# A change to a kernel

A Trainium2 kernel in raw Bass. Each change is traced through the code before it is run; then its result is given, and at the end why.

## The inputs

From the reference program:

~~~python
D_MODEL = 1024
BATCH = 1
SEQ = 256
DEPTH = 2
HEAD_DIM = 64
A_HEADS = 8
B_HEADS = 4
C_HEADS = 4
A_WIDTH = A_HEADS * HEAD_DIM
B_WIDTH = B_HEADS * HEAD_DIM
C_WIDTH = C_HEADS * HEAD_DIM
MIX_WIDTH = A_WIDTH + B_WIDTH + C_WIDTH
MOBA_BLOCK = 256
MOBA_TOPK = 3
MOBA_QCHUNK = 128
RET_CHUNK = 256
MLSTM_CHUNK = 128
PAD_MULT = 256
CONV_K = 4
RMS_EPS = 1e-6
HEAD_NORM_EPS = 1e-5
ROPE_BASE = 10000.0
SPLIT_SIZES = [A_WIDTH] * 4 + [B_WIDTH] * 4 + [C_WIDTH] * 5 + [C_HEADS, C_HEADS]
N_IN = sum(SPLIT_SIZES)
DEPTH_2 = 1
GRID_W = 64
D_MIX = D_MODEL
N_Q_HEADS = 8
N_KV_HEADS = 2
GQA_GROUP = N_Q_HEADS // N_KV_HEADS
ATTN_W = N_Q_HEADS * HEAD_DIM
KV_W = N_KV_HEADS * HEAD_DIM
LRU_W = D_MIX - ATTN_W
LRU_BLOCKS = 8
LRU_BW = LRU_W // LRU_BLOCKS
LRU_C = 8.0
CONV_W = 4
CONV_PAD_L = 2
ROPE_THETA = 10000.0
ROPE_HALF = HEAD_DIM // 2
Q_BLOCK = 128
N_EXPERTS = 32
TOP_K = 4
D_FF = D_MODEL
SWIGLU_ALPHA = 1.702
SWIGLU_LIMIT = 7.0
MOE_BLOCK = 256
NORM_EPS = 1e-5
def setup_inputs(seed=0):
    out = dict(first_inputs(seed))
    for name, value in second_inputs(seed + 1).items():
        if name != "x":
            out[name + "_2"] = value
    return out
def setup_inputs(seed=0):
    import zlib
    import numpy as np
    out = dict(_drawn_inputs(seed))
    spreads = {}
    factors = {'b_gate_2': 8.0, 'b_up_2': 24.172, 'b_down_2': 8.0}
    for name, (base, spread) in spreads.items():
        noise = np.random.default_rng([zlib.crc32(name.encode()), seed]).standard_normal(out[name].shape)
        drawn = base * np.exp(spread * noise) if base else spread * noise
        out[name] = __import__('jax').numpy.asarray(drawn.astype(out[name].dtype))
    for name, factor in factors.items():
        out[name] = (out[name] * factor).astype(out[name].dtype)
    return out
~~~

## The kernel

This version passes the check below. Parts that the changes do not touch are left out, as marked.

~~~python
from contextlib import ExitStack
import numpy as np
import concourse.bass as bass
from concourse import mybir
F32 = mybir.dt.float32
I32 = mybir.dt.int32
U32 = mybir.dt.uint32
ALU = mybir.AluOpType
ACT = mybir.ActivationFunctionType
AX = mybir.AxisListType.X
P = 128
D = 1024
S = 256
# ... lines 14 to 16 left out
DEPTH = 2
# ... lines 18 to 23 left out
T = 32
Q = P // T
QD = D // Q
SLOTS = 6
# ... lines 28 to 34 left out
LAYER_TURNS = 12
# ... lines 36 to 38 left out
DOWN_LOADS = [("w_down_2", h) for h in range(2)]
EXPERT_TURNS = len(GATE_UP_LOADS) + len(DOWN_LOADS)
TR_L, PJ_L, SC_L = 16, 18, 23
# ... lines 42 to 54 stand in the diff
HIDDEN = 2 * (S // T) - 1
RING = 9
RING_EXPERTS = 3
# ... lines 58 to 68 left out
COL2 = {k: DEPTH * N_ROWS1 + v for k, v in
        {"norm1": 0, "conv_w": 8, "conv_b": 24, "ba": 28, "bi": 36, "lam": 44, "attn_g": 52, "lru_g": 56, "norm2": 60}.items()}
N_ROWS = DEPTH * N_ROWS1 + 68
N_ROW_LOADS, N_PARAM_LOADS = 3, 9 + 6
def spots_of_ranks():
# ... lines 74 to 79 left out
    for light, at in enumerate(inner + [pairs - 1, 0]):
# ... lines 81 to 143 left out
def build(nc, ins, out):
    consts_at = ins["consts_at"]
    ctx = ExitStack()
    with ctx:
# ... lines 148 to 207 left out
        s1, s2 = four(flat2(agT))[:, :, 0:P], four(flat2(agT))[:, :, P:S]
        s3, s4 = four(flat2(vgB))[:, :, 0:P], four(flat2(vgB))[:, :, P:S]
        u4 = mem3[:, 0:S]
        products_of = {1: rawC[:, :, 3:3 + S]}
        def corner(g, i, j):
            if g == 4:
                return eC[:, i, 0:S].rearrange("p (h d) -> p h d", d=HD) if j else vC[:, i, :, 0:HD]
            return products_of[g][:, 2 * j:2 * j + 2, P * i:P * (i + 1)]
        def chunks_of(b, g=1):
            return b[:, 0:S].rearrange("p (c s) -> p c s", c=4 if g == 4 else 2)
        def weights_of(g, k, n):
            w = ring[:, g % SLOTS, :].rearrange("p (k n) -> p k n", n=512)
# ... lines 220 to 225 stand in the diff
        gel = four(xn_flat[:, 0:4 * S])
        lru_w = mem5[:, 0:2048].rearrange("p (u n) -> p u n", u=16)
# ... lines 228 to 237 left out
        def score_banks(pair):
            return PJ[0:2] if pair == 1 else SC
        SCORES_ARG, ONE_MINUS_ARG = (5, 6, 8, 9), (7, 10)
        EXP_RES, ROOT_RES, SQUARE_RES = (5, 6, 7, 8), (9, 10), (11, 12)
        def lam(i):
            return small[:, 136 + 8 * i:144 + 8 * i]
# ... lines 244 to 308 left out
        bank = [ctx.enter_context(nc.psum_tensor(f"bank{i}", [P, 512], F32)) for i in range(8)]
        PJ, TR, SC = bank[0:4], bank[4:6], bank[6:8]
# ... lines 311 to 320 left out
        w_in_slot = [sem(f"w_in_slot{i}") for i in range(SLOTS + 2)]
# ... lines 322 to 328 left out
        tr_ready, tr_used = sem("tr_ready"), sem("tr_used")
        pj_ready, pj_used = sem("pj_ready"), sem("pj_used")
        sc_ready, sc_used = sem("sc_ready"), sem("sc_used")
        sums_ready, product_ready = sem("sums_ready"), sem("product_ready")
        kept, folded, mixed = sem("kept"), sem("folded"), sem("mixed")
# ... lines 334 to 397 left out
        in_loads = [len([t for t in range(LAYER_TURNS - 1) if t % SLOTS == s]) for s in range(SLOTS)]
        slot_base = [DEPTH * n + 1 for n in in_loads]
        @block.sync
        def _(sp):
            sp.dma_start(x[:, 0, 0:512], ins["x"][0, 0:P, 0:512]).then_inc(x_in[0], 16)
            sp.dma_start(const[:, 0:2 * P], ins["consts"][:, 0:2 * P]).then_inc(ident_in, 16)
            def load(slot, dst, src):
                sp.dma_start(dst, src).then_inc(w_in_slot[slot], 16)
# ... lines 406 to 408 left out
            def slot_free(turn, l):
                if turn >= SLOTS:
                    sp.wait_ge(pj_ready, l * PJ_L + (PJ_0 + 2 * (turn - SLOTS + 1)))
                elif turn in (3, 4):
                    sp.wait_ge(out_ready, l * OUT_L + (OUT_0 - 4 + turn))
                else:
                    sp.wait_ge(pj_ready, l * PJ_L + [1, 3, 5, 0, 0, 1][turn])
                sp.sem_inc(load_begun, 1)
            for l in range(DEPTH):
                w_in, w_out = ins["w_in"][l], ins["w_out"][l]
                for turn in range(LAYER_TURNS - 1):
# ... lines 420 to 426 left out
                    if l == 0 and turn == 3:
                        for dst, src in param_loads:
                            sp.dma_start(dst, src).then_inc(params_in, 16)
# ... lines 430 to 455 left out
            def free_before_experts(n):
                if n < 4:
                    sp.wait_ge(pj_ready, PJ_0 + DEPTH * PJ_L + [4, 4, 6, 16][n])
# ... lines 459 to 462 left out
                elif n == 16:
                    sp.wait_ge(tr_ready, DEPTH * TR_L + TURNS2)
# ... lines 465 to 469 left out
            for n in EARLY_TURNS:
                if n == 9:
                    sp.wait_ge(y2_ready, 2)
                    for q in range(Q):
                        for dst, name in ((pair_gate_bias, "b_gate_2"), (pair_up_bias, "b_up_2")):
                            src = ins[name][0, 0, 512 * (q % 2):512 * (q % 2 + 1)]
                            sp.dma_start(dst[quarter[q], :], src.partition_broadcast(T)).then_inc(pair_bias_in, 16)
                free_before_experts(n)
                sp.sem_inc(load_begun, 1)
                e, at = load_of(n)
                load_turn(slice(FIRST_EXPERTS - 1, FIRST_EXPERTS) if e else slice(0, 1), at, n)
            def reload(one, first_n, turns):
                through, expert = {}, {}
                for n in range(first_n, first_n + turns):
# ... lines 484 to 496 left out
                    sp.sem_inc(load_begun, 1)
# ... lines 498 to 517 left out
        def _(pool):
            def load(dst, src, s):
                pool.dma_start(dst, src).then_inc(s, 16)
# ... lines 521 to 551 left out
            for n, sq in enumerate((sqA, sqL)):
# ... lines 553 to 575 left out
        def _(act):
# ... lines 577 to 579 left out
            for dst, src in row_loads:
                act.dma_start(dst, src).then_inc(rows_in, 16)
# ... lines 582 to 587 left out
            for l in range(DEPTH):
                def unit(u):
                    act.wait_ge(pj_ready, l * PJ_L + (PJ_0 + u + 1))
                    return PJ[u % 4]
                def used(i):
                    i.then_inc(pj_used, 1)
# ... lines 594 to 597 left out
                def softmax_exp(pair):
                    arg(5 + pair)
                    for h in (2 * pair, 2 * pair + 1):
                        for j, (a, b) in enumerate(((0, P), (P, CAUSAL))):
# ... lines 602 to 611 left out
                    act.wait_ge(x_ready, 2 * l + c + 1)
                    half_square(x, c, 1, xn, 64).then_inc(sq_ready, 1)
                for c in range(TC):
# ... lines 615 to 631 stand in the diff
                result(A(rw[:, 5, :], rw[:, 4, :], ACT.Ln))
                for c in range(2):
                    b = unit(4 + c)
                    used(A(qkA[:, 2 * c:2 * c + 2, :], b[:, :].rearrange("p (c s) -> p c s", c=2), ACT.Copy, scale=SCALE))
# ... lines 636 to 639 left out
                result(A(rw[:, 1, :], rw[:, 2, :], ACT.Exp, scale=-1.0))
                for h in range(C_HEADS):
                    act.dma_start(wC[:, h, 0:S], rw[h:h + 1, 8, :].unsqueeze(1).to_broadcast([1, P, S])).then_inc(row_spread, 16)
# ... lines 643 to 650 stand in the diff
                for pair in range(2):
                    act.wait_ge(wC_ready, l * C_HEADS + 2 * (pair + 1))
                    w = wC[:, 2 * pair:2 * pair + 2, :]
                    result(A(w, w, ACT.Exp, scale=-1.0))
                softmax_exp(0)
                for c in range(TC):
                    b = unit(10 + c)
                    used(A(vA[:, c, :], b[:, :], ACT.Copy))
                softmax_exp(1)
                act.wait_ge(qkC_ready, l + 1)
                for c in range(2):
                    b = unit(12 + c)[:, :].rearrange("p (c s) -> p c s", c=2)
                    A(agT[:, 2 * c:2 * c + 2, :], b, ACT.Copy)
# ... lines 664 to 666 left out
                for c in range(2):
                    b = unit(14 + c)[:, :].rearrange("p (c s) -> p c s", c=2)
                    A(rawB[:, 2 * c:2 * c + 2, :], b, ACT.Copy)
                    for r in range(0, P, HD):
                        top, bottom = slice(r, r + HD // 2), slice(r + HD // 2, r + HD)
                        A(swapB[top, 2 * c:2 * c + 2, :], b[bottom, :, :], ACT.Copy)
                        i = A(swapB[bottom, 2 * c:2 * c + 2, :], b[top, :, :], ACT.Copy)
                    i.then_inc(swapped_ready, 1)
                    act.wait_ge(swapped_ready, 2 * l + c + 1)
                    act.sem_inc(pj_used, 1)
                softmax_exp(3)
                for c in range(TC):
                    b = unit(16 + c)
                    A(vgB[:, c, :], b[:, :], ACT.Copy)
                    used(A(eB[:, c, :], b[:, 256:512], ACT.Tanh, scale=0.5))
            n_arg = [DEPTH * ARG_L]
            def arg2():
                n_arg[0] += 1
                act.wait_ge(act_arg, n_arg[0])
            def unit2(u):
                act.wait_ge(pj_ready, DEPTH * PJ_L + PJ_0 + u + 1)
                return PJ[u % 4]
            def used2(i):
                i.then_inc(pj_used, 1)
# ... lines 691 to 700 left out
            act.wait_ge(lru_w_zero, 1)
            for g, name in enumerate(("lru_wa_2", "lru_wi_2")):
                for d in range(2):
# ... lines 704 to 709 stand in the diff
            A(lam(3), lam(2), ACT.Ln).then_inc(act_res, 1)
            for c in range(TC):
# ... lines 712 to 720 stand in the diff
                        b[:, :].rearrange("p (g j d) -> p g j d", g=2, d=HD), ACT.Copy))
            for d in range(2):
                for g in range(2):
                    for h in range(2):
                        b = unit2(6 + 4 * d + 2 * g + h)
# ... lines 726 to 729 left out
                        used2(i)
# ... lines 731 to 744 left out
            for d in range(2):
                arg2()
# ... lines 747 to 752 left out
            for c in range(2):
                b = unit2(14 + c)
                used2(A(gel[:, 2 * c:2 * c + 2, :], b[:, :].rearrange("p (c s) -> p c s", c=2), ACT.Gelu_apprx_tanh))
# ... lines 756 to 761 left out
            for n, (dst, src) in enumerate(((sqA, ao), (sqL, gate[0][0]))):
                act.wait_ge(act_arg, DEPTH * ARG_L + 11 + n)
                A(dst[:, :, :], src[:, :, :], ACT.Square).then_inc(act_res, 1)
            n_arg[0] = DEPTH * ARG_L + 12
            act.wait_ge(roww_in, 32)
            for q in range(Q):
                w2 = roww[quarter[q], :].rearrange("k (h p b c) -> k h b p c", h=2, b=2, c=2)[:, q // 2, q % 2, :, :]
                A(w2q[quarter[q], :].rearrange("k (p c) -> k p c", c=2), w2, ACT.Copy).then_inc(w2q_ready, 1)
            for c in range(TC):
# ... lines 771 to 773 left out
                if c == 0:
                    act.wait_ge(rows0_turned, 1)
                    A(hT[:, 0:4, 0:P], PJ[0][:, :].rearrange("p (k s) -> p k s", k=4), ACT.Copy).then_inc(hT0_ready, 1)
            A(expL[:, 0, 0:1], ones[:, 0:1], ACT.Exp).then_inc(exp_ready, 1)
            act.wait_ge(pow_res, DEPTH * POW_L + 5)
            for c in range(TC):
                i = A(xn[:, c, :], x[:, c, :], ACT.Copy, scale=small[:, 32 + c:33 + c])
            i.then_inc(xn_ready, 1)
            act.wait_ge(exp_ready, 1)
            arg2()
# ... lines 784 to 786 left out
            act.sem_inc(ex["ht_out"], 1 + PAIR)
            turns = DEPTH * TR_L + 26
            act.wait_ge(tr_ready, turns)
            A(gatesT, TR[turns % 2][0:E, 0:S], ACT.Copy).then_inc(gatesT_ready, 1)
            for b in range(PAIR):
                act.wait_ge(ex["xt"], b + 1)
                A(xT_pair[b], (GB, UB)[b][:, 0:QD], ACT.Copy).then_inc(ex["xt_out"], 1)
# ... lines 794 to 796 left out
            act.sem_inc(ex["uc"], 1)
# ... lines 798 to 800 left out
            A(xT, XTB, ACT.Copy).then_inc(ex["xt_out"], 1)
# ... lines 802 to 804 left out
            def turned_hidden(j, src=HTB):
                at = act.value_load(hid_at[0:1, bass.ds(j, 1)], min_val=0, max_val=(HIDDEN - 1) * QD)
                act.wait_ge(ex["ht"], j + 1)
                A(hT_all[:, bass.ds(at, QD)].rearrange("p (c n) -> p c n", c=4), rows_of_turned(src, 0),
                  ACT.Copy).then_inc(ex["ht_out"], 1)
            def first_turned_hidden():
                act.wait_ge(ex["ht"], PAIR + 1)
                A(hT_all[:, 0:QD].rearrange("p (c n) -> p c n", c=4), rows_of_turned(HTB, 1), ACT.Copy).then_inc(first_hidden, 1)
                act.wait_ge(first_hidden, 1)
                A(hT_all[:, QD:2 * QD].rearrange("p (c n) -> p c n", c=4), rows_of_turned(HTB, 0),
                  ACT.Copy).then_inc(ex["ht_out"], 1)
            def gate_up(j, turned):
                act.wait_ge(ex["g"], j + 1)
                act.wait_ge(ex["h"], j + 1)
                A(u_sb, UB[2 * T:4 * T, :], ACT.Copy).then_inc(ex["uc"], 1)
                act.wait_ge(ex["xt"], j + 2)
                A(xT, XTB, ACT.Copy).then_inc(ex["xt_out"], 1)
# ... lines 822 to 837 left out
            A(xn[:, 0, 0:512], xn[:, 0, 0:512], ACT.Copy, scale=small[:, 32:33]).then_inc(x_ready, 1)
# ... lines 839 to 841 left out
        def _(pe):
            mm = nc.tensor.matmul
            tp = nc.tensor.transpose
            def arrived(slot, n):
                pe.wait_ge(w_in_slot[slot], n * 16)
# ... lines 847 to 862 left out
            pe.sem_inc(pj_ready, PJ_0)
            pe.sem_inc(out_ready, OUT_0)
# ... lines 865 to 874 left out
            for l in range(DEPTH):
                def pj(u):
                    if u >= 4:
                        pe.wait_ge(pj_used, l * PJ_L + (u - 3))
                    return PJ[u % 4]
                def tr(u):
                    if l or u:
                        pe.wait_ge(tr_used, l * TR_L + max(u, 1))
                    return TR[u % 2]
                def sc(u):
                    if u >= 2:
                        pe.wait_ge(sc_used, l * SC_L + (u - 1))
                    return SC[u % 2]
                def group(g, kind, parts=(0, 1)):
                    slot, n = g % SLOTS, IN_GROUPS[g][1]
                    arrived(slot, l * in_loads[slot] + (g // SLOTS + 1))
                    w = slot_cols(slot, n)
                    for j in parts:
                        b = pj(2 * g + j)
                        i = project_T(b, w, 2 * j) if kind == "T" else project(b, w, j, n)
                        i.then_inc(pj_ready, 1)
# ... lines 896 to 912 left out
                def a_out(pair):
                    b = sc([12, 15, 20, 21][pair])
                    pe.wait_ge(tr_used, l * TR_L + [9, 11, 13, 16][pair])
# ... lines 916 to 924 left out
                pe.wait_ge(tr_used, l * TR_L + 2)
                arrived(0, l * in_loads[0] + 1)
# ... lines 927 to 930 left out
                pe.wait_ge(tr_used, l * TR_L + 3)
# ... lines 932 to 934 left out
                project(b, w, 0, n, range(6, KC)).then_inc(pj_ready, 1)
                b = pj(1)
                pe.wait_ge(tr_used, l * TR_L + 4)
# ... lines 938 to 945 stand in the diff
                            i = mm(b[:, 0:S], moving[:, k, :], w[:, k, :], start=(first and k == 0), stop=(k == 3),
                                   skip_group_check=True)
                        for j in range(2) if g < 4 else ():
                            for k in range(4):
                                i = mm(b[:, P * j:P * (j + 1)], w[:, k, P * j:P * (j + 1)], moving[:, k, :],
# ... lines 951 to 957 stand in the diff
                    product("M1", a, weights_of(g, 0, 0), hT0[:, 0:4, :])
                    pe.wait_ge(sums_ready, 4 * l + 3)
                    product("M3", m, weights_of(g, 1, 1), s4)
                    pe.wait_ge(sums_ready, 4 * l + 4)
                    pe.wait_ge(mixed, seven(MIXED, l, g, "T3"))
                    product("M7", f, weights_of(g, 0, 1), s3)
                    pe.wait_ge(kept, seven(KEPT, l, g, "M3"))
                    pe.wait_ge(mixed, seven(MIXED, l, g, "T2"))
                    product("M6", m, weights_of(g, 0, 0), s2)
                    pe.wait_ge(mixed, seven(MIXED, l, g, "T1"))
                    product("M5", e, weights_of(g, 1, 1), s1)
                    product("M2", a, weights_of(g, 1, 0), hT0[:, 4:8, :], first=False)
# ... lines 970 to 976 stand in the diff
                    for c in range(TC):
                        i = tp(b[0:C_HEADS, S * g + P * c:S * g + P * (c + 1)],
# ... lines 979 to 981 left out
                pe.wait_ge(kept, seven(KEPT, l, 1, "C11"))
                pe.wait_ge(folded, seven(FOLDED, l, 1, "C21"))
# ... lines 984 to 987 left out
                for g, row in enumerate((7, 1)):
                    for c in range(TC):
# ... lines 990 to 996 stand in the diff
                        causal_scores(C_SCORES[h], qkC[:, 2 + h // 2, :], qkC[:, h // 2, :], HD * (h % 2)).then_inc(sc_ready, 1)
                slot, n = 5 % SLOTS, IN_GROUPS[5][1]
                arrived(slot, l * in_loads[slot] + 1)
                b, w = pj(10), slot_cols(slot, n)
                project(b, w, 0, n, range(2))
                pe.wait_ge(folded, seven(FOLDED, l, 4, "C21"))
                pe.wait_ge(tr_used, l * TR_L + 7)
                c_scores(range(C_HEADS))
                project(b, w, 0, n, range(2, KC)).then_inc(pj_ready, 1)
                pe.wait_ge(pj_used, l * PJ_L + 8)
                a_scores(0)
                group(5, "tok", (1,))
                pe.wait_ge(pj_used, l * PJ_L + 10)
                pe.wait_ge(sc_used, l * SC_L + 4)
                for c in range(TC):
                    b = sc(6 + c)
                    for h in range(C_HEADS):
                        o = b[:, (HD + 1) * h:(HD + 1) * (h + 1)]
                        lhs = [wC[:, h, 0:P]] if c == 0 else [wC[:, h, P:S], wC[:, h, S:CAUSAL]]
                        for s, w in enumerate(lhs):
# ... lines 1017 to 1031 left out
                arrived(3, l * in_loads[3] + 2)
                arrived(4, l * in_loads[4] + 2)
                w_out = [slot_cols(3, 512), slot_cols(4, 512)]
                def out_rows(k, lhs, first=False, chunks=range(TC)):
                    for c in chunks:
                        for h in range(2):
                            mm(PJ[2 * c + h][:, :], lhs[:, P * c:P * (c + 1)], w_out[h][:, k, :], start=first, stop=False)
                pe.wait_ge(pj_used, l * PJ_L + 18)
# ... lines 1040 to 1057 left out
                pe.wait_ge(tr_used, l * TR_L + 14)
# ... lines 1059 to 1062 left out
                for c in range(TC):
                    for h in range(B_HEADS):
                        o = b[:, 256 * c + HD * h:256 * c + HD * (h + 1)]
                        lhs = [sB[:, h, 0:P]] if c == 0 else [sB[:, h, P:S], sB[:, h, S:CAUSAL]]
                        for s, w in enumerate(lhs):
# ... lines 1068 to 1080 left out
                if l == DEPTH - 1:
                    pe.wait_ge(params_in, 16 * N_PARAM_LOADS)
                    pe.wait_ge(tr_used, DEPTH * TR_L)
                    tp(TR[0][:, 0:N_ROWS], rows[0:N_ROWS, :], ident[0:N_ROWS, 0:N_ROWS]).then_inc(tr_ready, 1)
                out_rows(3, agT[:, 3, :])
                pe.wait_ge(tr_used, l * TR_L + 17)
                for c in range(TC):
                    for h in range(2):
                        for k in range(2):
                            i = mm(PJ[2 * c + h][:, :], yT[:, k, P * c:P * (c + 1)], w_out[h][:, 4 + k, :], start=False,
                                   stop=(k == 1))
                        i.then_inc(out_ready, 1)
            tr_n = [2 + DEPTH * TR_L]
            def tr2(u=0):
                pe.wait_ge(tr_used, tr_n[0] - 1)
                tr_n[0] += 1
                return TR[tr_n[0] % 2]
            def pj2(u):
                if u >= 4:
                    pe.wait_ge(pj_used, DEPTH * PJ_L + u - 3)
                return PJ[u % 4]
            def group2(g, kind, u, parts=(0, 1)):
                slot, n = g, IN2_GROUPS[g][1]
                arrived(slot, DEPTH * in_loads[slot] + 1)
                w = slot_cols(slot, n)
                for j in parts:
                    b = pj2(u + j)
                    i = project_T(b, w, 2 * j) if kind == "T" else project(b, w, j, n)
                    i.then_inc(pj_ready, 1)
            pe.wait_ge(xn_ready, 2 * DEPTH + 1)
            turn_chunk(tr2, 0)
            pe.wait_ge(tr_used, tr_n[0] - 1)
            arrived(1, DEPTH * in_loads[1] + 1)
# ... lines 1114 to 1117 left out
            pe.wait_ge(tr_used, tr_n[0])
# ... lines 1119 to 1121 left out
            project(b, w, 0, n, range(6, KC)).then_inc(pj_ready, 1)
            b = pj2(1)
            pe.wait_ge(tr_used, tr_n[0] - 1)
# ... lines 1125 to 1132 stand in the diff
                b = pj2(6 + u)
                for j in range(2):
                    i = mm(b[:, S * j:S * (j + 1)], lru_w[:, 2 * u + j, :], xc[:, 2 * (u % 2) + j, :], start=True,
                           stop=True, skip_group_check=True)
                i.then_inc(pj_ready, 1)
            def scores2(pair):
                if pair == 1:
                    pe.wait_ge(pj_used, DEPTH * PJ_L + 14)
                elif pair > 1:
# ... lines 1142 to 1149 left out
            group2(3, "T", 14, (0,))
            pe.wait_ge(qk_ready, 1)
            for chunks in ((4,), (0, 1), (2, 3)):
                b = tr2()
                for n, ch in enumerate(chunks):
# ... lines 1155 to 1159 left out
            pe.wait_ge(tr_used, tr_n[0])
# ... lines 1161 to 1163 left out
            project_T(b, w, 2, (1,)).then_inc(pj_ready, 1)
# ... lines 1165 to 1173 left out
            def out2(pair):
                pe.wait_ge(tr_used, tr_n[0])
# ... lines 1176 to 1182 left out
            def attn_rows(ks, chunks=range(TC)):
                pe.wait_ge(y2_ready, 1 if ks[0] in (0, 2) else 2)
                for c in chunks:
                    for k in ks:
                        for h in range(2):
                            i = mm(PJ[2 * c + h][:, :], yT[:, k, P * c:P * (c + 1)], w_attn[:, k, 512 * h:512 * (h + 1)], start=(k == 0),
# ... lines 1189 to 1197 left out
            arrived(4, DEPTH * in_loads[4] + 1)
            pe.wait_ge(pj_used, DEPTH * PJ_L + 16)
# ... lines 1200 to 1229 left out
            pe.wait_ge(tr_used, tr_n[0])
# ... lines 1231 to 1323 left out
            pe.wait_ge(tr_used, first_turned)
            route(0)
            pe.wait_ge(tr_used, tr_n[0])
# ... lines 1327 to 1402 left out
            pe.sem_inc(ex["y"], 1)
            pe.sem_inc(ex["ht"], PAIR)
# ... lines 1405 to 1408 left out
            def gate_up(downs, j, weights, first=False):
# ... lines 1410 to 1412 left out
                if first:
                    pe.wait_ge(one_hot_ready, j - 1)
                    pe.sem_inc(banks_clear, 1)
# ... lines 1416 to 1427 left out
            def down(last, j, weights, pieces=None):
# ... lines 1429 to 1435 left out
                pe.sem_inc(banks_clear, 1)
# ... lines 1437 to 1481 left out
            pe.sem_inc(banks_clear, 1)
# ... lines 1483 to 1498 left out
            pe.sem_inc(banks_clear, 1)
# ... lines 1500 to 1510 left out
        def _(v):
# ... lines 1512 to 1514 left out
            for c in range(TC):
                v.wait_ge(x_in[c], 16 * (TC - c))
                v.sem_inc(x_ready, 1)
# ... lines 1518 to 1527 left out
            def tr2_done(i):
                i.then_inc(tr_used, 1)
# ... lines 1530 to 1548 left out
            v.tensor_copy(cols_all[:, 0:DEPTH * N_ROWS1], TR[1][:, 0:DEPTH * N_ROWS1]).then_inc(tr_used, 1)
            normalised(1)
            v.wait_ge(tr_used, 1)
# ... lines 1552 to 1554 left out
            for l in range(DEPTH):
# ... lines 1556 to 1559 left out
                def tr(u):
                    v.wait_ge(tr_ready, l * TR_L + (u + 2))
                    return TR[u % 2]
                def tr_done(i):
                    i.then_inc(tr_used, 1)
                def sc(u):
                    v.wait_ge(sc_ready, l * SC_L + (u + 1))
                    return SC[u % 2]
# ... lines 1568 to 1571 left out
                def head_norm(w, gate, ready):
# ... lines 1573 to 1576 left out
                    st.do(tt(yBC, yBC, bc(s, HD), ALU.subtract))
# ... lines 1578 to 1581 left out
                    st.do(tt(flat, flat, gate, ALU.mult))
                    n_pow[0] += 1
                    v.wait_ge(pow_res, n_pow[0])
# ... lines 1585 to 1634 stand in the diff
                tr_done(ts(rw[:, 1, :], b[0:C_HEADS, S:512], gb_all[:, l, 1:2], None, ALU.add))
                v.wait_ge(tr_used, l * TR_L + 6)
                st.do(ts(rw[:, 2, :], rw[:, 1, :], -1.0, None, ALU.mult))
# ... lines 1638 to 1640 left out
                v.wait_ge(kept, seven(KEPT, l, 1, "C11"))
                v.wait_ge(folded, seven(FOLDED, l, 1, "C21"))
# ... lines 1643 to 1667 left out
                st.do(stt(out=rw[:, 5, :], in0=rw[:, 1, :], scalar=0.0, in1=rw[:, 5, :], op0=ALU.min, op1=ALU.subtract))
                st.do(v.tensor_tensor_scan(rw[:, 6, :], rw[:, 7, :], rw[:, 5, :], 0.0, ALU.mult, ALU.add))
                st.do(tt(rw[:, 7, :], rw[:, 0, :], rw[:, 6, :], ALU.subtract))
                st.do(v.tensor_tensor_scan(rw[:, 8, :], rw[:, 7, :], rw[:, 7, :], 0.0, ALU.max, ALU.max))
                arg(tt(rw[:, 2, :], rw[:, 6, :], rw[:, 8, :], ALU.add))
                result(4)
                gated(qkC[:, :, :], eg[:, :, :], qkC[:, :, :]).then_inc(qkC_ready, 1)
                acol, emcol = small[:, 80:88], small[:, 88:96]
# ... lines 1676 to 1684 stand in the diff
                st.wait()
                for h in range(C_HEADS):
                    ts(wC[:, h, 0:S], wC[:, h, 0:S], acol[:, h:h + 1], 0.0, ALU.subtract, ALU.max).then_inc(wC_ready, 1)
# ... lines 1688 to 1692 left out
                v.wait_ge(pj_used, l * PJ_L + 2)
# ... lines 1694 to 1746 left out
                v.wait_ge(pj_used, l * PJ_L + 10)
# ... lines 1748 to 1753 left out
                v.wait_ge(pj_used, l * PJ_L + 14)
# ... lines 1755 to 1759 left out
                v.wait_ge(pj_used, l * PJ_L + 16)
# ... lines 1761 to 1779 left out
                v.wait_ge(pj_used, l * PJ_L + 18)
# ... lines 1781 to 1787 left out
                def add(c, h):
                    part = slice(512 * h, 512 * (h + 1))
                    v.wait_ge(out_ready, l * OUT_L + (OUT_0 + 2 * c + h + 1))
                    tt(x[:, c, part], x[:, c, part], PJ[2 * c + h][:, :], ALU.add).then_inc(x_ready if h else xh_ready, 1)
# ... lines 1792 to 1824 left out
            col = lambda key, i, n=1: cols_all[:, COL2[key] + i:COL2[key] + i + n]
            norm1 = lambda k: col("norm1", k, 4)
# ... lines 1827 to 1832 left out
            v.wait_ge(tr_used, 2 + DEPTH * TR_L)
# ... lines 1834 to 1840 left out
            def arg2(i):
                i.then_inc(act_arg, 1)
# ... lines 1843 to 1857 stand in the diff
            st.do(ts(lam(4), lam(2), -1.0, None, ALU.add))
            st.do(ts(lam(5), lam(4), 0.0, None, ALU.is_equal))
            result2()
            st.go(tt(lam(3), lam(3), lam(5), ALU.add))
            st.do(tt(lam(4), lam(4), lam(5), ALU.add))
            st.go(tt(lam(3), lam(3), lam(1), ALU.mult))
            st.do(v.reciprocal(lam(4), lam(4)))
            st.go(tt(lam(3), lam(3), lam(4), ALU.mult))
# ... lines 1866 to 1872 stand in the diff
                        i = ts(xc[:, c, :], lraw[:, c, 0:S], col("conv_w", c), col("conv_b", c), ALU.mult, ALU.add)
                    else:
                        i = stt(out=xc[:, c, :], in0=lraw[:, c, j:j + S], scalar=col("conv_w", 4 * j + c), in1=xc[:, c, :],
# ... lines 1876 to 1880 left out
            for c in range(TC):
                f = qk[:, c, :, :]
                v.wait_ge(pj_used, DEPTH * PJ_L + 5 + c)
# ... lines 1884 to 1908 left out
            for d in range(2):
                v.wait_ge(pj_used, DEPTH * PJ_L + 10 + 4 * d)
                c8 = lam(5)[:, 4 * d:4 * d + 4].unsqueeze(2).to_broadcast([P, LC, S])
                arg2(stt(out=gate[d][0][:, :, :], in0=gate[d][0][:, :, :], scalar=1.0, in1=c8, op0=ALU.add, op1=ALU.mult))
# ... lines 1913 to 1923 left out
            def one_minus_a2(d):
                t = gate[d][0][:, :, :]
                v.wait_ge(decay_squared, d + 1)
                arg2(stt(out=t, in0=decay_sq[d][:, :, :], scalar=1.0, in1=t, op0=ALU.add, op1=ALU.mult))
# ... lines 1928 to 1936 left out
            def weighted(src, key, chunks, first, ready):
                for n, c in enumerate(chunks):
# ... lines 1939 to 1980 left out
            v.wait_ge(pj_used, DEPTH * PJ_L + 16)
            v.wait_ge(tr_used, n_tr[0])
# ... lines 1983 to 1996 left out
            v.sem_inc(tr_used, 1)
# ... lines 1998 to 2013 left out
            v.sem_inc(tr_used, 1)
# ... lines 2015 to 2031 left out
            def select(at0, at1, ready, of=K("slot_iota")[:, 0:T], dst=sel):
                st2.go(ts(dst[:, 0, :], of, at0, None, ALU.is_equal))
                ts(dst[:, 1, :], of, at1, None, ALU.is_equal).then_inc(ready, 1)
# ... lines 2035 to 2046 left out
            v.tensor_copy(logitsT[:, 0:P], PJ[0][:, 0:P]).then_inc(logitsT_out, 1)
            st.go(tt(K("tri"), K("tri"), ident, ALU.subtract))
            v.wait_ge(logitsT_ready, 2)
            v.tensor_copy(logitsT[:, P:2 * P], PJ[1][:, 0:P]).then_inc(logitsT_out, 1)
# ... lines 2051 to 2085 left out
            v.sem_inc(totals_read, 1)
# ... lines 2087 to 2093 left out
            def weighted_tokens(dst, src):
                tt(as_chunks(dst), by_chunk(src), by_chunk(w2q), ALU.mult).then_inc(ex["xs_out"], 1)
# ... lines 2096 to 2098 left out
            v.sem_inc(ex["gc"], 1)
# ... lines 2100 to 2111 left out
            v.sem_inc(tr_used, 1)
# ... lines 2113 to 2117 left out
            v.sem_inc(tr_used, 1)
# ... lines 2119 to 2126 left out
            v.sem_inc(tr_used, 1)
# ... lines 2128 to 2135 left out
            v.sem_inc(tr_used, 1)
            st.do(v.tensor_tensor_scan(ncum[0:1, :], ones[0:1, 0:E], nblk[0:1, :], 0.0, ALU.mult, ALU.add))
            v.tensor_copy(n_through[:, :], ncum).then_inc(count_ready, 1)
            tt(n_first[:, :], ncum, nblk, ALU.subtract).then_inc(count_ready, 1)
# ... lines 2140 to 2155 left out
            v.wait_ge(tr_used, n_tr[0])
            v.sem_inc(ex["gt_out"], 1)
            v.sem_inc(ex["y_out"], 1)
            v.sem_inc(ex["h"], 1)
# ... lines 2160 to 2167 left out
            v.sem_inc(ex["gc"], PAIR)
# ... lines 2169 to 2175 left out
            v.sem_inc(ex["uc"], PAIR)
# ... lines 2177 to 2184 left out
            def expert_biases(rows_done):
# ... lines 2186 to 2188 left out
                v.sem_inc(bias_free, 1)
# ... lines 2190 to 2213 left out
            def first_gate_up(j, step):
# ... lines 2215 to 2223 left out
                v.sem_inc(ex["gc"], 1)
                v.sem_inc(ex["gm"], 1)
# ... lines 2226 to 2254 left out
            v.sem_inc(bias_row, 3)
            with v.Fori(0, expert_0) as b:
                down(b)
            with v.Fori(2, E) as e:
                v.wait_ge(bias_row, e * 3 - 3)
                v.sem_inc(bias_free, 1)
# ... lines 2261 to 2316 left out
~~~

## The check

Each version is built for the chip and then run in the instruction-level simulator with its race detector on. The run must end, and the outputs must be finite and agree with the reference within bounds. A version can fail by a data race, a semaphore race, a deadlock, NaN or inf, wrong values, a read of memory that it has not written, or a refusal by the build. The simulator fills memory that was never written with NaN and refuses most reads of bytes that still belong to an earlier tile. The race detector takes semaphore waits and drains, with what follows from them, as order. Queue order serves between TensorE's matmuls and transposes, except in the row-tile case below; on another engine it does not order a compute instruction's write after an earlier compute instruction's read, whatever the distance. It also counts as data races, when nothing orders them, two engines on one PSUM bank and 32-partition quadrant, reads included; two matmuls from different row tiles of one tiling mode into one bank and quadrant; and two Pool instructions in which different Q7 cores both read or both write the same 16 partitions, the cores being counted from each operand's start partition. A wait on an engine's compute instruction covers its earlier compute instructions. Most reads of SBUF or PSUM bytes last written under another tensor's name are refused, padding included.

## Change 1, to the kernel above

~~~diff
--- before.py
+++ after.py
@@ -42,13 +42,16 @@
 ARG_L, RES_L, POW_L = 8, 10, 4
 OUT_L = 4
 PJ_0, OUT_0 = 5, 2
-SEVEN = {g: n for n, g in enumerate((1, 4))}
+SEVEN = {1: 0, 4: 1, 0: 0}
+PER_LAYER = 2
+FIRST_UNIT = {1: 2, 4: 8, 0: 2}
+ROW_FORM = (4,)
 PRODUCTS = {name: n + 1 for n, name in enumerate(("M1", "M3", "M7", "M6", "M5", "M2"))}
 KEPT = {name: n + 1 for n, name in enumerate(("M1", "M3", "C11"))}
 FOLDED = {name: n + 1 for n, name in enumerate(("U2", "U4", "C22", "C12", "C21"))}
 MIXED = {name: n + 1 for n, name in enumerate(("T3", "T2", "T1", "T4"))}
 def seven(steps, l, g, name):
-    return (l * len(SEVEN) + SEVEN[g]) * len(steps) + steps[name]
+    return (l * PER_LAYER + SEVEN[g]) * len(steps) + steps[name]
 A_STEPS = 4
 LAST_LOAD = E * EXPERT_TURNS - 1
 UNUSED = -3.0e38
@@ -220,6 +223,7 @@
             return w[:, 4 * k:4 * k + 4, S * n:S * (n + 1)]
         free_at = consts_at["swap"][0]
         lraw = mem2[:, :].rearrange("p (c s) -> p c s", c=4)
+        products_of[0] = lraw[:, :, 2:2 + S]
         xc, sq2 = four(mem3[:, 0:4 * S]), four(mem3[:, 4 * S:8 * S])
         gate = [[four(mem1[:, 0:4 * S]), four(mem1[:, 4 * S:8 * S])], [four(flat2(vA)), four(flat2(vgB))]]
         decay2, decay_sq = [agT, eg], [sq2, xc]
@@ -615,17 +619,18 @@
                     b = unit(c)
                     A(cg[:, c, :], b[:, 0:264], ACT.Copy)
                     used(A(eC[:, c, 256:512], b[:, 0:256], ACT.Tanh, scale=0.5))
-                def keep(g, product, dst, b):
+                def keep(g, l, product, dst, b):
                     act.wait_ge(product_ready, seven(PRODUCTS, l, g, product))
                     A(dst, chunks_of(b, g), ACT.Copy).then_inc(kept, 1)
-                def keep_first(g):
-                    keep(g, "M1", corner(g, 1, 0), PJ[2 * g % 4])
-                    keep(g, "M3", corner(g, 0, 1), PJ[(2 * g + 1) % 4])
-                def keep_corner(g):
-                    keep(g, "M2", corner(g, 0, 0), PJ[2 * g % 4])
-                    act.sem_inc(pj_used, 2)
-                keep_first(1)
-                keep_corner(1)
+                def keep_first(g, l):
+                    keep(g, l, "M1", corner(g, 1, 0), PJ[FIRST_UNIT[g] % 4])
+                    keep(g, l, "M3", corner(g, 0, 1), PJ[FIRST_UNIT[g] % 4 + 1])
+                def keep_corner(g, l):
+                    keep(g, l, "M2", corner(g, 0, 0), PJ[FIRST_UNIT[g] % 4])
+                    if g not in ROW_FORM:
+                        act.sem_inc(pj_used, 2)
+                keep_first(1, l)
+                keep_corner(1, l)
                 arg(1)
                 result(A(rw[:, 3, :], rw[:, 2, :], ACT.Exp))
                 arg(2)
@@ -643,8 +648,8 @@
                 for c in range(2):
                     b = unit(6 + c)
                     used(A(qkA[:, 4 + 2 * c:6 + 2 * c, :], b[:, :].rearrange("p (c s) -> p c s", c=2), ACT.Copy))
-                keep_first(4)
-                keep(4, "M2", corner(4, 0, 0), PJ[0])
+                keep_first(4, l)
+                keep_corner(4, l)
                 for c, name in enumerate(("C12", "C22")):
                     act.wait_ge(folded, seven(FOLDED, l, 4, name))
                     used(A(eC[:, c, 0:S], eC[:, c, 0:S], ACT.Tanh, scale=0.5))
@@ -704,6 +709,7 @@
                     for j in range(2):
                         act.dma_start(lru_w[HD * j:HD * (j + 1), 8 * d + 4 * g:8 * d + 4 * g + 4, HD * j:HD * (j + 1)],
                                       ins[name][0, d].rearrange("(c j) i o -> j i c o", j=2)[j]).then_inc(lru_w_in, 16)
+            keep_first(0, DEPTH)
             arg2()
             A(lam(1), lam(0), ACT.Exp).then_inc(act_res, 1)
             arg2()
@@ -712,9 +718,7 @@
                 b = unit2(c)
                 A(qk[:, c, 8:10, :], b[:, 0:P].rearrange("p (g d) -> p g d", d=HD), ACT.Copy)
                 used2(A(v2[:, c, :], b[:, P:2 * P], ACT.Copy))
-            for c in range(2):
-                b = unit2(2 + c)
-                used2(A(lraw[:, 2 * c:2 * c + 2, 2:2 + S], b[:, :].rearrange("p (c s) -> p c s", c=2), ACT.Copy))
+            keep_corner(0, DEPTH)
             for c in range(TC):
                 b = unit2(4 + c)
                 used2(A(qk[:, c, 0:8, :].rearrange("p (j g) d -> p g j d", g=2),
@@ -938,8 +942,8 @@
                 project(b, w, 1, n, range(4))
                 pe.wait_ge(tr_used, l * TR_L + 5)
                 project(b, w, 1, n, range(4, KC)).then_inc(pj_ready, 1)
-                def seven_products(g):
-                    a, m, f, e = PJ[2 * g % 4], PJ[(2 * g + 1) % 4], SC[1], SC[0]
+                def seven_products(g, l):
+                    a, m, f, e = PJ[FIRST_UNIT[g] % 4], PJ[FIRST_UNIT[g] % 4 + 1], SC[1], SC[0]
                     hT0, hT1 = hT[:, :, 0:P], hT[:, :, P:S]
                     def product(name, b, w, moving, first=True):
                         for k in range(4) if g == 4 else ():
@@ -951,7 +955,7 @@
                                        start=(first and (j, k) == (0, 0)), stop=(k == 3), skip_group_check=True)
                         return i.then_inc(product_ready, 1) if name in PRODUCTS else i.then_inc(pj_ready, 2)
                     arrived(g, l * in_loads[g] + 1)
-                    if g == 1:
+                    if g < 2:
                         pe.wait_ge(sc_used, l * SC_L)
                     else:
                         pe.wait_ge(pj_used, l * PJ_L + 6)
@@ -970,7 +974,7 @@
                     pe.wait_ge(folded, seven(FOLDED, l, g, "C22"))
                     pe.wait_ge(mixed, seven(MIXED, l, g, "T4"))
                     product("M4", f, weights_of(g, 0, 1), hT1[:, 4:8, :], first=False)
-                seven_products(1)
+                seven_products(1, l)
                 pe.wait_ge(pj_used, l * PJ_L + 2)
                 b = tr(4)
                 for g in range(2):
@@ -990,7 +994,7 @@
                         i = tp(turned[:, 8 * g + 4 * c:8 * g + 4 * c + 4], rw[:, row, P * c:P * (c + 1)],
                                ident[0:C_HEADS, 0:C_HEADS])
                 i.then_inc(tr_ready, 1)
-                seven_products(4)
+                seven_products(4, l)
                 pe.wait_ge(qkC_ready, l + 1)
                 def c_scores(heads):
                     for h in heads:
@@ -1125,8 +1129,10 @@
             project(b, w, 1, n, range(4))
             pe.wait_ge(tr_used, tr_n[0])
             project(b, w, 1, n, range(4, KC)).then_inc(pj_ready, 1)
-            group2(0, "T", 2)
+            seven_products(0, DEPTH)
             group2(2, "tok", 4)
+            pe.wait_ge(kept, seven(KEPT, DEPTH, 0, "C11"))
+            pe.wait_ge(folded, seven(FOLDED, DEPTH, 0, "C21"))
             pe.wait_ge(lru_w_in, 16 * 8)
             pe.wait_ge(xc_ready, 1)
             for u in range(8):
@@ -1585,50 +1591,58 @@
                     stt(out=yBC, in0=yBC, scalar=0.5, in1=bc(small[:, 32:40], HD), op0=ALU.mult,
                         op1=ALU.mult).then_inc(ready, 1)
                 hT0, hT1 = hT[:, :, 0:P], hT[:, :, P:S]
+                def sum_rows(l):
+                    tt(s1, hT1[:, 0:4, :], hT1[:, 4:8, :], ALU.add).then_inc(sums_ready, 1)
+                    v.wait_ge(sums_ready, 4 * l + 1)
+                    tt(s2, s1, hT0[:, 0:4, :], ALU.subtract).then_inc(sums_ready, 1)
+                    v.wait_ge(sums_ready, 4 * l + 2)
+                    tt(s4, hT0[:, 4:8, :], s2, ALU.subtract).then_inc(sums_ready, 1)
+                    tt(s3, hT0[:, 0:4, :], hT1[:, 0:4, :], ALU.subtract).then_inc(sums_ready, 1)
                 v.wait_ge(tr_used, l * TR_L + 5)
-                tt(s1, hT1[:, 0:4, :], hT1[:, 4:8, :], ALU.add).then_inc(sums_ready, 1)
-                v.wait_ge(sums_ready, 4 * l + 1)
-                tt(s2, s1, hT0[:, 0:4, :], ALU.subtract).then_inc(sums_ready, 1)
-                v.wait_ge(sums_ready, 4 * l + 2)
-                tt(s4, hT0[:, 4:8, :], s2, ALU.subtract).then_inc(sums_ready, 1)
-                tt(s3, hT0[:, 0:4, :], hT1[:, 0:4, :], ALU.subtract).then_inc(sums_ready, 1)
-                def mix_weights(g):
+                sum_rows(l)
+                def mix(g, l, name):
                     b11, b12 = weights_of(g, 0, 0), weights_of(g, 0, 1)
                     b21, b22 = weights_of(g, 1, 0), weights_of(g, 1, 1)
-                    def mix(name, dst, a, b, op):
-                        tt(dst, a, b, op).then_inc(mixed, 1)
-                        v.wait_ge(mixed, seven(MIXED, l, g, name))
-                    v.wait_ge(w_in_slot[g], 16 * (l * in_loads[g] + 1))
-                    mix("T3", b12, b22, b12, ALU.subtract)
-                    v.wait_ge(product_ready, seven(PRODUCTS, l, g, "M1"))
-                    mix("T2", b11, b12, b11, ALU.add)
-                    v.wait_ge(product_ready, seven(PRODUCTS, l, g, "M3"))
-                    mix("T1", b22, b22, b11, ALU.subtract)
-                    v.wait_ge(product_ready, seven(PRODUCTS, l, g, "M7"))
-                    mix("T4", b12, b21, b11, ALU.subtract)
-                def fold(g, product, dst, b, other):
+                    if name == "T3":
+                        v.wait_ge(w_in_slot[g], 16 * (l * in_loads[g] + 1))
+                        i = tt(b12, b22, b12, ALU.subtract)
+                    elif name == "T2":
+                        v.wait_ge(product_ready, seven(PRODUCTS, l, g, "M1"))
+                        i = tt(b11, b12, b11, ALU.add)
+                    elif name == "T1":
+                        v.wait_ge(product_ready, seven(PRODUCTS, l, g, "M3"))
+                        i = tt(b22, b22, b11, ALU.subtract)
+                    else:
+                        v.wait_ge(product_ready, seven(PRODUCTS, l, g, "M7"))
+                        i = tt(b12, b21, b11, ALU.subtract)
+                    i.then_inc(mixed, 1)
+                    v.wait_ge(mixed, seven(MIXED, l, g, name))
+                def mix_weights(g, l):
+                    for name in MIXED:
+                        mix(g, l, name)
+                def fold(g, l, product, dst, b, other):
                     if product == "M4":
-                        v.wait_ge(pj_ready, l * PJ_L + PJ_0 + 2 * g + 2)
+                        v.wait_ge(pj_ready, l * PJ_L + PJ_0 + FIRST_UNIT[g] + 2)
                     else:
                         v.wait_ge(product_ready, seven(PRODUCTS, l, g, product))
                     return tt(dst, chunks_of(b, g), other, ALU.add).then_inc(folded, 1)
-                def fold_most(g):
-                    m, f, e = PJ[(2 * g + 1) % 4], SC[1], SC[0]
+                def fold_most(g, l):
+                    m, f, e = PJ[FIRST_UNIT[g] % 4 + 1], SC[1], SC[0]
                     v.wait_ge(kept, seven(KEPT, l, g, "M3"))
-                    fold(g, "M6", corner(g, 1, 0), m, corner(g, 1, 0))
+                    fold(g, l, "M6", corner(g, 1, 0), m, corner(g, 1, 0))
                     v.wait_ge(folded, seven(FOLDED, l, g, "U2"))
-                    fold(g, "M5", chunks_of(u4, g), e, corner(g, 1, 0))
+                    fold(g, l, "M5", chunks_of(u4, g), e, corner(g, 1, 0))
                     v.wait_ge(folded, seven(FOLDED, l, g, "U4"))
-                    fold(g, "M7", corner(g, 1, 1), f, chunks_of(u4, g))
+                    fold(g, l, "M7", corner(g, 1, 1), f, chunks_of(u4, g))
                     tt(corner(g, 0, 1), corner(g, 0, 1), chunks_of(u4, g), ALU.add).then_inc(folded, 1)
-                def fold_last(g):
+                def fold_last(g, l):
                     v.wait_ge(folded, seven(FOLDED, l, g, "C12"))
-                    fold(g, "M4", corner(g, 1, 0), SC[1], corner(g, 1, 0))
+                    fold(g, l, "M4", corner(g, 1, 0), SC[1], corner(g, 1, 0))
                 st.go(v.memset(rawC[:, :, 0:3], 0.0))
                 n_tr[0] += TR_L - 4
-                mix_weights(1)
-                fold_most(1)
-                fold_last(1)
+                mix_weights(1, l)
+                fold_most(1, l)
+                fold_last(1, l)
                 v.wait_ge(params_in, 16 * N_PARAM_LOADS)
                 b = tr(4)
                 st.go(ts(rw[:, 0, :], b[0:C_HEADS, 0:S], gb_all[:, l, 0:1], None, ALU.add))
@@ -1676,9 +1690,9 @@
                 b = tr(5)
                 tr_done(v.tensor_copy(small[:, 80:96], b[:, 0:16]))
                 v.wait_ge(tr_used, l * TR_L + 7)
-                mix_weights(4)
-                fold_most(4)
-                fold_last(4)
+                mix_weights(4, l)
+                fold_most(4, l)
+                fold_last(4, l)
                 v.wait_ge(row_spread, 16 * C_HEADS * (l + 1))
                 for h in range(C_HEADS):
                     st.go(ts(wC[:, h, S:CAUSAL], wC[:, h, P:S], acol[:, 4 + h:5 + h], 0.0, ALU.subtract, ALU.max))
@@ -1843,15 +1857,19 @@
             def result2():
                 res.n += 1
                 res.wait()
+            v.wait_ge(tr_used, DEPTH * TR_L + 6)
+            sum_rows(DEPTH)
             st.go(v.memset(lraw[:, :, 0:2], 0.0))
             st.go(v.memset(lraw[:, :, 2 + S:3 + S], 0.0))
             st.go(ts(half_b, col("ba", 0, 16), 0.5, None, ALU.mult))
             st.do(ts(lam(0), col("lam", 0, 8), -1.0, None, ALU.mult))
+            arg2(tt(lam(0), lam(0), col("lam", 0, 8), ALU.min))
+            for name in ("T3", "T2", "T1"):
+                mix(0, DEPTH, name)
             for c in range(TC):
                 i = stt(out=x[:, c, :], in0=x[:, c, :], scalar=small[:, 32 + 2 * c:33 + 2 * c], in1=roww[:, :], op0=ALU.mult,
                         op1=ALU.mult)
                 i.then_inc(x_ready, 1)
-            arg2(tt(lam(0), lam(0), col("lam", 0, 8), ALU.min))
             result2()
             arg2(ts(lam(2), lam(1), 1.0, None, ALU.add))
             v.wait_ge(act_arg, DEPTH * ARG_L + 2)
@@ -1866,7 +1884,11 @@
             st.do(ts(lam(5), col("lam", 0, 8), -1.0, 0.0, ALU.mult, ALU.max))
             st.do(tt(lam(3), lam(3), lam(5), ALU.add))
             st.do(ts(lam(5), lam(3), -LRU_C / 2, None, ALU.mult))
-            v.wait_ge(pj_used, DEPTH * PJ_L + 4)
+            mix(0, DEPTH, "T4")
+            fold_most(0, DEPTH)
+            fold_last(0, DEPTH)
+            v.wait_ge(kept, seven(KEPT, DEPTH, 0, "C11"))
+            v.wait_ge(folded, seven(FOLDED, DEPTH, 0, "C21"))
             for j in range(4):
                 for c in range(LC):
                     if j == 0:
~~~

### Trace

1. The hunks, in order.
- Constants: `SEVEN` gains key 0 at offset 0; `PER_LAYER = 2`; `FIRST_UNIT` gives units 2, 8, 2; `ROW_FORM = (4,)`.
- `products_of[0]` is `lraw[:, :, 2:2+S]`, in `mem2`.
- Activation helpers take `l`. `keep_corner` adds 2 to `pj_used` for g not in `ROW_FORM`.
- Layer group 4: the M2 keep goes through `keep_corner(4, l)`.
- Second block: `keep_first(0, DEPTH)` before the lambda activations. `keep_corner(0, DEPTH)` replaces the copies of units 2 and 3.
- TensorE: `seven_products(0, DEPTH)` on PJ[2], PJ[3], SC[0], SC[1] replaces `group2(0, "T", 2)`. Waits on `kept` and `folded` follow group 2.
- VectorE: `sum_rows`, `mix`, `fold_*` take `l`; the second block gains the sums (agT, vgB), the mixes in ring slot 0 and the folds (u4 in `mem3`). The wait on `pj_used` at `DEPTH * PJ_L + 4` goes.

2. Does the renumbering disturb the layers? `2 * g % 4` was 2 for g=1 and 0 for g=4; `FIRST_UNIT[g] % 4` gives 2 and 0. The M4 waits were `2 * g + 2`, 4 and 10; now 2+2 and 8+2. `len(SEVEN)` would now be 3, but `PER_LAYER` keeps 2. Layer 0 g=4, M1 is (0+1)*6+1 = 7, as before. `keep_corner(4, l)` skips the `sem_inc`, so group 4 is unchanged.

3. Are the second block's counts right? Two layers with two groups give 24 products; M1 waits for (4+0)*6+1 = 25. `kept` starts from 12, `folded` from 20, `mixed` from 16, and `seven` gives 13, 21 and 17 first. `sums_ready` stands at 8 and `4 * l + 1` is 9. `in_loads[0]` counts turns 0 and 6, so `arrived(0, 5)` asks for the load that `group2(0, ...)` asked for. M4 adds 2 to `pj_ready`: 36+5+2 becomes 45, and `fold` waits for 36+5+2+2 = 45. All close.

4. Is hT whole before the sums? TensorE's turn count starts at `2 + DEPTH * TR_L` = 34, and four hT turns bring it to 38. `v.wait_ge(tr_used, DEPTH * TR_L + 6)` is 38. The copies that raise it are in lines left out; the count fits. The weights in slot 0 are mixed in place: T3 writes b12 before M7, T2 writes b11 after M1, T1 writes b22 after M3, T4 writes b12 after M7. The writes of T2, T1 and T4 each wait for the product that read the old value. The expert load into that slot waits for `PJ_0 + DEPTH * PJ_L + 4`, which M4 supplies.

5. Can VectorE and Activation wait on each other? M1 needs hT and slot 0, M3 needs the third sum; neither needs Activation. `keep_first(0, DEPTH)` therefore ends, then comes `arg2()`, whose argument VectorE issues before T3. VectorE's T2 and T1 need only M1 and M3. The later `result2()` calls need the lambda activations, which follow `keep_first` on Activation. T4 needs M7, which needs T3. M4 needs `folded` C22, which needs M6, M5 and M7. No cycle appears.

6. Do the folds use legal and filled operands? `fold` adds one PSUM tensor and one SBUF tensor, fp32. Corners have shape [P, 2, 128], as has `chunks_of(b, 0)`. u4 overlaps xc, but VectorE writes xc only after waiting for `folded` C21, the last fold. The same wait and `kept` C11 order the reads of lraw, so the removed `pj_used` wait is replaced for the data. What else last used `mem2` is in lines left out.

7. Are the banks free? PJ[2] and PJ[3] are next written by units 6 and 7, after TensorE's waits on `kept` C11 and `folded` C21, which also cover SC[0] and SC[1] before the scores. Group 2's units 4 and 5 come earlier and write PJ[0] and PJ[1]; they depend on `pj_used` alone.

8. What can raise `pj_used` to those counts? At the start it is 36. `pj2(4)` waits for 37, meaning unit 0 has been read from PJ[0]; `pj2(5)` waits for 38, meaning unit 1 has been read from PJ[1]. Activation's order is now:
- `keep_first(0, DEPTH)`;
- lambda activations;
- `used2(A(v2[:, c, :], b[:, P:2 * P], ACT.Copy))` for c = 0 and 1, +1 each at completion;
- `keep_corner(0, DEPTH)`: wait for M2, a copy, then `act.sem_inc(pj_used, 2)`.
The last is a semaphore instruction of its own, not an update attached to a copy. The Trainium skill's PSUM page says that sequencer instructions wait only for earlier engine instructions to be dispatched, not completed. Can the +2 arrive while the v2 copies are unfinished?

9. The wait in front of the +2 is `product_ready` at M2. Backwards from M2 on TensorE: M5 waits for mixed T1, M6 waits for `kept` M3 and mixed T2, M7 for T3. VectorE's T1 to T3 wait for products and the slot only. `kept` M3 comes from `keep_first`, which here stands before the v2 copies, so it covers nothing of them. The lambda results also precede those copies. No step on the path to M2 waits for a v2 copy.

10. Is the same true in the layers, where `keep_corner(1, l)` also adds 2? There `used(...)` of units 0 and 1 stands before `keep_first(1, l)`. M6 waits for `kept` M3, which covers those earlier Activation instructions, and M2 follows M6. So the +2 is ordered after their increments. The swapB code shows the same care: it waits for `swapped_ready` before `act.sem_inc(pj_used, 1)`. The reordered second block loses this chain.

11. Does some later wait still protect the banks? After M4 TensorE goes straight to `group2(2, "tok", 4)`. M4 needs C22 and T4, both VectorE work that waits on lambda results, products and `kept` M3, and none waits for a v2 copy. The new waits on `kept` C11 and `folded` C21 come after group 2. So with 36 plus the free-standing 2, both 37 and 38 are met with units 0 and 1 unread. TensorE could then write PJ[0] while Activation reads it. In ordinary timing the copies finish long before M2, so values would likely be right.

12. The riskiest new places by data, lraw and the mixed weights, close on the printed lines, except `mem2`'s earlier use. The fault is the order of increments on `pj_used`: `pj2(4)`'s wait for 37 can be met by unit 0's completion or by the `sem_inc` of 2, with nothing ordering the two. The bank conflict on PJ[0] and PJ[1] is a consequence. The detector should meet the ambiguous wait first, so the forecast is a semaphore race. The doubt left is whether the detector orders a `sem_inc` behind earlier instructions of its engine; the swapB wait suggests it does not.

Verdict before the run: it fails with a semaphore race (chance of passing: 30 in 100).

### Result

The version failed with a semaphore race.

~~~text
SemaphoreRace: PE (I-2396) waits for semaphore $136 pj_used >= 37, which can be met by Activation (I-1007) (incremented it to 37) and also by Activation (I-1013) (incremented it to 40): on hardware the wait may pass after either.
~~~

## Trying a fix

Steps 8 to 12 found this. I-1007 is unit 0's `v2` copy, raising `pj_used` from 36 to 37. I-1013 is `act.sem_inc(pj_used, 2)` in `keep_corner(0, DEPTH)`, raising it to 40. TensorE's I-2396 is the wait for 37 in `pj2(4)`.

~~~diff
--- before.py
+++ after.py
@@ -629,4 +629,5 @@
                     keep(g, l, "M2", corner(g, 0, 0), PJ[FIRST_UNIT[g] % 4])
                     if g not in ROW_FORM:
+                        act.wait_ge(pj_used, l * PJ_L + FIRST_UNIT[g])
                         act.sem_inc(pj_used, 2)
                 keep_first(1, l)
~~~

Activation now waits for 38 before adding 2, so that addition follows both `v2` increments counted by `pj2(4)` and `pj2(5)`. Those copies need only units 0 and 1, issued before the products, so no cycle appears. In the layers the same wait asks for `l * PJ_L + 2`, already supplied by earlier copies. No count or space changes. The main remaining risk is a hidden fault in the earlier uses of `mem2`, `mem3` or the sum buffers. Chance of passing: 79 in 100.

The patched version passed the check.

The run confirms that the added wait removes the semaphore race and that no other fault shows in the simulator; the patched version was not run on a chip. The patch cures the fault: the +2 now follows both v2 increments. It gives up no part of the change, and only lets Activation wait for its own copies. It does not wait for the M2 copy, but TensorE's wait on `kept` C11 before units 6 and 7 covers that.

## Why change 1 failed

The rule comes from the message: a wait must not be open to either of two increments with no order between them. An increment that the wait did not count is safe when it is ordered after the wait, or after the increments that the wait counted.

Before the change, the second block attached each increment for units 0 to 3 to the copy that read the bank, so none stood free of its engine's earlier copies.

The Trainium skill's PSUM page says sequencer instructions wait only for dispatch, so with the failing version a chip may let TensorE write PJ[0] or PJ[1] during the copy out of it; not run.

The trace in hindsight. The forecast before the first run was right. Steps 8 and 9 decided it: a free-standing +2, and no path to M2 through a v2 copy. Step 10 found the chain that protects the layers, and step 11 that no other wait before group 2 covers the v2 copies.

The result settles step 12's doubt: the detector does not order a `sem_inc` behind its engine's earlier copies. Step 4's hT copies and the earlier use of `mem2` in steps 6 and 12 rested on left-out lines; the patched version's pass shows no fault there in the simulator. The bank conflict of step 11 is a consequence of the same early increment, not a second fault, and the patched version lacks it.

To carry over. When a helper that ends in a free-standing `sem_inc` is called at a new place, check that the `sem_inc` is ordered after the completion of the earlier copies whose increments the waits on that semaphore count, by a wait or an explicit drain of its engine or a chain through another, or that it comes after those waits themselves. A wait that gave this order at the old call may now stand before those copies.
